# A change to a kernel

A Trainium2 kernel in Tile for eight cores. Each change is traced through the code before it is run; then its result is given, and at the end why.

## The inputs

From the reference program:

~~~python
D_MODEL = 1024
BATCH = 1
SEQ = 2048
DEPTH = 1
GDN_HEADS = 8
GDN_HEAD_DIM = 128
GDN_WIDTH = GDN_HEADS * GDN_HEAD_DIM
GDN_CONV = 4
CHUNK = 64
CONV_WIDTH = 1024
SHORT_CONV = 3
MIX_WIDTH = GDN_WIDTH + CONV_WIDTH
EPS = 1e-6
PROJ_SPLITS = (
    3 * GDN_WIDTH,
    GDN_WIDTH,
    GDN_HEADS,
    GDN_HEADS,
    CONV_WIDTH,
    CONV_WIDTH,
    CONV_WIDTH,
    CONV_WIDTH,
)
PROJ_WIDTH = sum(PROJ_SPLITS)
kernel_name = "hybrid_gdn_shortconv_block"
_drawn_inputs = setup_float32
def setup_float32(seed: int = 0) -> dict:
    key = jax.random.key(0)
    ks = jax.random.split(key, 12)
    f32 = jnp.float32
    x = jax.random.normal(ks[0], (BATCH, SEQ, D_MODEL), f32)
    norm_in_w = 1.0 + 0.02 * jax.random.normal(ks[1], (DEPTH, D_MODEL), f32)
    w_in = jax.random.normal(ks[2], (DEPTH, D_MODEL, PROJ_WIDTH), f32) * D_MODEL ** -0.5
    conv_qkv_w = jax.random.normal(ks[3], (DEPTH, GDN_CONV, 3 * GDN_WIDTH), f32) * GDN_CONV ** -0.5
    A_log = jnp.log(jax.random.uniform(ks[4], (DEPTH, GDN_HEADS), f32, minval=1.0, maxval=16.0))
    dt = jnp.exp(jax.random.uniform(ks[5], (DEPTH, GDN_HEADS), f32,
                                    minval=math.log(1e-3), maxval=math.log(1e-1)))
    dt_bias = dt + jnp.log(-jnp.expm1(-dt))
    gdn_norm_w = 1.0 + 0.02 * jax.random.normal(ks[6], (DEPTH, GDN_HEAD_DIM), f32)
    conv_w = jax.random.normal(ks[7], (DEPTH, SHORT_CONV, CONV_WIDTH), f32) * SHORT_CONV ** -0.5
    conv_b = 0.01 * jax.random.normal(ks[8], (DEPTH, CONV_WIDTH), f32)
    w_out = jax.random.normal(ks[9], (DEPTH, MIX_WIDTH, D_MODEL), f32) * MIX_WIDTH ** -0.5
    final_norm_w = 1.0 + 0.02 * jax.random.normal(ks[10], (D_MODEL,), f32)
    return {"x": x, "norm_in_w": norm_in_w, "w_in": w_in, "conv_qkv_w": conv_qkv_w,
            "A_log": A_log, "dt_bias": dt_bias, "gdn_norm_w": gdn_norm_w,
            "conv_w": conv_w, "conv_b": conv_b, "w_out": w_out,
            "final_norm_w": final_norm_w}
def setup_float32(seed=0):
    import zlib
    import numpy as np
    out = dict(_drawn_inputs(seed))
    spreads = {}
    factors = {'norm_in_w': 2.811, 'gdn_norm_w': 7.763, 'conv_b': 8.0, 'final_norm_w': 2.923}
    for name, (base, spread) in spreads.items():
        noise = np.random.default_rng([zlib.crc32(name.encode()), seed]).standard_normal(out[name].shape)
        drawn = base * np.exp(spread * noise) if base else spread * noise
        out[name] = jnp.asarray(drawn.astype(out[name].dtype))
    for name, factor in factors.items():
        out[name] = (out[name] * factor).astype(out[name].dtype)
    return out
def setup_inputs():
    return {k: jnp.asarray(v).astype(jnp.bfloat16) for k, v in setup_float32(0).items()}
~~~

## The kernel

This version passes the check below. Lines that stand in the diff are not repeated here, as marked.

~~~python
from concourse import mybir
import concourse.bass as bass
BF = mybir.dt.bfloat16
F32 = mybir.dt.float32
I32 = mybir.dt.int32
AF = mybir.ActivationFunctionType
OP = mybir.AluOpType
GROUPS = [list(range(8))]
EPS = 1e-6
def input_shard_spec():
    return {}
def bc(ap, axis, n):
    u = ap.unsqueeze(axis)
    shp = list(u.shape)
    shp[axis] = n
    return u.to_broadcast(shp)
def kernel(tc, ins, outs):
    nc = tc.nc
    out = outs[0]
    x = ins["x"][0]
    w_in = ins["w_in"][0].rearrange("(k p) c -> p k c", p=128)
    w_out = ins["w_out"][0].rearrange("(k p) c -> p k c", p=128)
    cq = ins["conv_qkv_w"][0]
    cw = ins["conv_w"][0]
    pid = nc.sync.partition_id()
    from contextlib import ExitStack
    with ExitStack() as es:
        cst = es.enter_context(tc.sbuf_pool(name="cst", bufs=1))
        big = es.enter_context(tc.sbuf_pool(name="big", bufs=4))
        wk = es.enter_context(tc.sbuf_pool(name="wk", bufs=2))
# ... lines 31 to 73 stand in the diff
        nc.vector.tensor_copy(out=ident[:], in_=identf[:])
        uincl = cst.tile([128, 128], F32, name="uincl")
        nc.vector.tensor_tensor(out=uincl[:], in0=ji[:], in1=ii[:], op=OP.is_le)
        lstr = cst.tile([128, 128], F32, name="lstr")
        nc.vector.tensor_tensor(out=lstr[:], in0=ji[:], in1=ii[:], op=OP.is_gt)
        uinb = cst.tile([128, 128], BF, name="uinb")
        nc.vector.tensor_copy(out=uinb[:], in_=uincl[:])
        ustr = cst.tile([128, 128], F32, name="ustr")
        nc.vector.tensor_tensor(out=ustr[:], in0=ji[:], in1=ii[:], op=OP.is_lt)
        xu = cst.tile([128, 128], F32, name="xu")
        nc.vector.tensor_tensor(out=xu[:], in0=xi[:], in1=ustr[:], op=OP.mult)
        onef = cst.tile([128, 128], F32, name="onef")
        nc.vector.memset(onef[:], 1.0)
        oneb = cst.tile([128, 1], BF, name="oneb")
        nc.vector.memset(oneb[:], 1.0)
        nh = cst.tile([128, 8], F32, name="nh")
# ... lines 90 to 95 stand in the diff
            nc.vector.tensor_scalar(out=t[:], in0=xu[:], scalar1=float(2 ** l), scalar2=None, op0=OP.is_ge)
            gl.append(t)
        msk = []
        for l in range(7):
            t = cst.tile([128, 128], BF, name=f"msk{l}")
            nc.vector.tensor_tensor(out=t[:], in0=gl[l][:], in1=gl[l + 1][:], op=OP.subtract)
            msk.append(t)
        E = []
        for l in range(1, 7):
# ... lines 105 to 127 stand in the diff
            nc.vector.reciprocal(out=rstd[:, h:h + 1], in_=rstd[:, h:h + 1])
            xs = wk.tile([128, 1024], BF, tag="yo", name="xs", bufs=1)
            nc.vector.tensor_scalar(out=xs[:], in0=xt[h][:], scalar1=rstd[:, h:h + 1], scalar2=None, op0=OP.mult)
            pt = ps.tile([128, 8, 128], BF, tag="g", name="pt")
            for kb in range(8):
# ... lines 133 to 143 stand in the diff
        pre = cst.tile([128, 2, 8], F32, name="pre")
        gsend = cst.tile([128, 8, 2, 2], F32, name="gsend")
        gall = cst.tile([128, 8, 2, 2], F32, name="gall")
        nc.vector.tensor_tensor(out=pre[:], in0=pg[:, :, 8:16], in1=bc(dtb[:], 1, 2), op=OP.add)
        nc.scalar.activation(out=pre[:], in_=pre[:], func=AF.Softplus)
        th = cst.tile([128, 2, 8], F32, name="th")
        nc.scalar.activation(out=th[:], in_=pg[:, :, 0:8], func=AF.Tanh, scale=0.5)
        nc.scalar.activation(out=negA[:], in_=alg[:], func=AF.Exp)
        nc.vector.tensor_scalar(out=gsend[:, :, :, 0].rearrange("p s h -> p h s"), in0=th[:], scalar1=0.5, scalar2=0.5, op0=OP.mult, op1=OP.add)
        nc.vector.scalar_tensor_tensor(out=gsend[:, :, :, 1].rearrange("p s h -> p h s"), in0=pre[:], scalar=-1.0, in1=bc(negA[:], 1, 2), op0=OP.mult, op1=OP.mult)
        with tc.collective(replica_groups=GROUPS, shared_outs=[gall[:]], sems=1, stream="gate") as cc:
# ... lines 155 to 160 stand in the diff
        nc.vector.tensor_copy(out=gv[:].rearrange("p (h r) -> p h r", h=2), in_=gall[:, :, :, 1].rearrange("p r h -> p h r"))
        pgc = ps.tile([128, 3, 16], F32, tag="g", name="pgc")
        mm(pgc[:, 0, :], uincl[:], gv[:])
        mm(pgc[:, 1, :], lstr[:], gv[:])
# ... lines 165 to 170 stand in the diff
            pd = ps.tile([128, 4, 128], F32, tag="g", name="pd")
            pe = ps.tile([128, 4, 128], F32, tag="lev", bufs=1, name="pe")
            for n in range(4):
                c = sb * 4 + n
                lg = wk.tile([128, 128], F32, name="lg")
# ... lines 176 to 297 stand in the diff
                for m in range(2):
# ... lines 299 to 306 stand in the diff
                pqm = ps.tile([128, 2, 2, 128], F32, tag="g", name="pqm")
                s2 = slice(n2 * 2, n2 * 2 + 2)
                for m in range(2):
                    n = n2 * 2 + m
# ... lines 311 to 429 stand in the diff
~~~

## The check

Each version is built for the chip and then run in the instruction-level simulator with its race detector on. The run must end, and the outputs must be finite and agree with the reference within bounds. A version can fail by a data race, a semaphore race, a deadlock, NaN or inf, wrong values, a read of memory that it has not written, or a refusal by the build. The simulator fills memory that was never written with NaN and refuses most reads of bytes that still belong to an earlier tile. Tile gives a tile its slot at its first write; tiles of one tag take their slots in the order in which the code first writes them, while other ready work may be reordered; a deadlock over slots is found when the kernel is built.

## Change 1, to the kernel above

~~~diff
--- before.py
+++ after.py
@@ -31,43 +31,37 @@
         ps = es.enter_context(tc.psum_pool(name="ps", bufs=2))
         def mm(o, l, r, start=True, stop=True, **kw):
             return nc.tensor.matmul(o, lhsT=l, rhs=r, start=start, stop=stop, **kw)
-        xt = [cst.tile([128, 1024], BF, name=f"xt{h}") for h in range(2)]
+        xt = [cst.tile([128, 1024], BF, name="xt0"), wk.tile([128, 1024], BF, tag="yt", name="xt1", bufs=1)]
         nc.sync.dma_start(out=xt[0][:], in_=x[bass.ds(pid * 128, 128), :])
         prm = cst.tile([32, 128], BF, name="prm")
         nc.vector.memset(prm[:], 0.0)
-        nc.sync.dma_start(out=prm[0:8, :], in_=ins["norm_in_w"][0].rearrange("(k p) -> k p", p=128))
+        prn = cst.tile([32, 128], BF, name="prn")
+        nc.vector.memset(prn[:], 0.0)
+        nc.scalar.dma_start(out=prn[0:8, :], in_=ins["norm_in_w"][0].rearrange("(k p) -> k p", p=128))
+        nc.scalar.dma_start(out=prn[8:9, :], in_=ins["gdn_norm_w"][:, :])
         wab = cst.tile([128, 8, 16], BF, name="wab")
-        nc.sync.dma_start(out=wab[:], in_=w_in[:, :, 4096:4112])
+        nc.scalar.dma_start(out=wab[:], in_=w_in[:, :, 4096:4112])
         dtb = cst.tile([128, 8], BF, name="dtb")
-        nc.sync.dma_start(out=dtb[:], in_=ins["dt_bias"][:, :].to_broadcast([128, 8]))
+        nc.scalar.dma_start(out=dtb[:], in_=ins["dt_bias"][:, :].to_broadcast([128, 8]))
         alg = cst.tile([128, 8], BF, name="alg")
-        nc.sync.dma_start(out=alg[:], in_=ins["A_log"][:, :].to_broadcast([128, 8]))
+        nc.scalar.dma_start(out=alg[:], in_=ins["A_log"][:, :].to_broadcast([128, 8]))
+        nc.sync.dma_start(out=xt[1][:], in_=x[bass.ds(pid * 128 + 1024, 128), :])
+        nc.sync.dma_start(out=prm[8:20, :], in_=cq[:, :].rearrange("j (b c) -> j b c", b=3)[:, :, bass.ds(pid * 128, 128)])
+        nc.sync.dma_start(out=prm[20:23, :], in_=cw[:, bass.ds(pid * 128, 128)])
+        nc.sync.dma_start(out=prm[23:24, :], in_=ins["conv_b"][:, bass.ds(pid * 128, 128)])
         COLS = [0, 1024, 2048, 3072, 6160, 5136, 4112, 7184]
         W = [cst.tile([128, 8, 128], BF, name=f"w{i}") for i in range(8)]
         def loadw(i):
-            nc.sync.dma_start(out=W[i][:], in_=w_in[:, :, bass.ds(pid * 128 + COLS[i], 128)])
+            return nc.sync.dma_start(out=W[i][:], in_=w_in[:, :, bass.ds(pid * 128 + COLS[i], 128)])
+        loadw(1)
         loadw(0)
-        loadw(1)
-        loadw(2)
-        nc.sync.dma_start(out=prm[8:20, :], in_=cq[:, :].rearrange("j (b c) -> j b c", b=3)[:, :, bass.ds(pid * 128, 128)])
-        nc.sync.dma_start(out=prm[20:23, :], in_=cw[:, bass.ds(pid * 128, 128)])
-        nc.sync.dma_start(out=prm[23:24, :], in_=ins["conv_b"][:, bass.ds(pid * 128, 128)])
-        nc.sync.dma_start(out=prm[24:25, :], in_=ins["gdn_norm_w"][:, :])
-        loadw(3)
-        nc.sync.dma_start(out=xt[1][:], in_=x[bass.ds(pid * 128 + 1024, 128), :])
-        for i in range(4, 8):
-            loadw(i)
-        fnw = cst.tile([128, 1024], BF, name="fnw")
-        nc.sync.dma_start(out=fnw[:], in_=ins["final_norm_w"][:].unsqueeze(0).to_broadcast([128, 1024]))
-        wo = cst.tile([128, 16, 1024], BF, name="wo")
-        for i in range(4):
-            nc.sync.dma_start(out=wo[:, 4 * i:4 * i + 4, :], in_=w_out[:, 4 * i:4 * i + 4, :])
         ji = cst.tile([128, 128], I32, name="ji")
         ii = cst.tile([128, 128], I32, name="ii")
         nc.gpsimd.iota(ji[:], [[0, 128]], base=0, channel_multiplier=1)
         nc.gpsimd.iota(ii[:], [[1, 128]], base=0, channel_multiplier=0)
         xi = cst.tile([128, 128], I32, name="xi")
         nc.vector.tensor_tensor(out=xi[:], in0=ji[:], in1=ii[:], op=OP.bitwise_xor)
+        pairi = cst.tile([128, 128], I32, name="pairi")
         identf = cst.tile([128, 128], F32, name="identf")
         nc.vector.tensor_tensor(out=identf[:], in0=ji[:], in1=ii[:], op=OP.is_equal)
         ident = cst.tile([128, 128], BF, name="ident")
@@ -90,6 +84,9 @@
         nc.vector.memset(nh[:], -0.5)
         epst = cst.tile([128, 1], F32, name="epst")
         nc.vector.memset(epst[:], EPS)
+        pair = cst.tile([128, 128], F32, name="pair")
+        nc.vector.tensor_single_scalar(out=pairi[:], in_=xi[:], scalar=63, op=OP.bitwise_and)
+        nc.vector.tensor_scalar(out=pair[:], in0=pairi[:], scalar1=0.0, scalar2=None, op0=OP.is_equal)
         gl = []
         for l in range(8):
             t = cst.tile([128, 128], BF, name=f"gge{l}")
@@ -105,23 +102,33 @@
             t = cst.tile([128, 4, 128], BF, name=f"E{l}")
             nc.gpsimd.tensor_copy(out=t[:], in_=bc(ident[:], 1, 4))
             E.append(t)
+        pn = ps.tile([128, 32], BF, tag="g", name="pn")
+        nc.tensor.transpose(pn[:], prn[:], ident[0:32, 0:32])
+        nw = cst.tile([128, 16], F32, name="nw")
+        nc.vector.tensor_copy(out=nw[:], in_=pn[:, 0:16])
+        gnw = nw[:, 8:9]
         pp = ps.tile([128, 32], BF, tag="g", name="pp")
         nc.tensor.transpose(pp[:], prm[:], ident[0:32, 0:32])
         par_t = cst.tile([128, 32], F32, name="par_t")
         nc.vector.tensor_copy(out=par_t[:], in_=pp[:])
-        nw = par_t[:, 0:8]
         def cqw(b, j):
             return par_t[:, 8 + j * 3 + b:9 + j * 3 + b]
         def cww(j):
             return par_t[:, 20 + j:21 + j]
         cbb = par_t[:, 23:24]
-        gnw = par_t[:, 24:25]
         ss = cst.tile([128, 2], F32, name="ss")
         rstd = cst.tile([128, 2], F32, name="rstd")
         mine = [cst.tile([128, 8, 128], BF, name=f"mine{h}") for h in range(2)]
         ev = [[big.tile([128, 8, 4, 128], BF, tag="big", name=f"ev{h}{g}") for g in range(2)] for h in range(2)]
         junk = cst.tile([128, 1024], BF, name="junk")
         pg = ps.tile([128, 2, 16], F32, tag="o", bufs=1, name="pg")
+        mine_inst = [[None, None], [None, None]]
+        def gather(h, g):
+            sl = slice(4 * g, 4 * g + 4)
+            with tc.collective(replica_groups=GROUPS, shared_outs=[ev[h][g][:]], sems=1, stream=f"ag{h}{g}") as cc:
+                (recv,) = cc.sems
+                inc = cc.remote_dma_broadcast_einops(ev[h][g][:].rearrange("p r k t -> p r (k t)"), mine[h][:, sl, :].rearrange("p k t -> p (k t)"), remote_sem=recv, repeat="R p f -> S p R f")
+                cc.wait_inc(recv, inc, acquire=[ev[h][g][:]])
         for h in range(2):
             nc.scalar.activation(out=junk[:], in_=xt[h][:], func=AF.Square, accum_out=ss[:, h:h + 1])
             nc.scalar.activation(out=rstd[:, h:h + 1], in_=ss[:, h:h + 1], func=AF.Sqrt, scale=1.0 / 1024, bias=epst[:])
@@ -133,11 +140,9 @@
                 nc.tensor.transpose(pt[:, kb, :], xs[:, kb * 128:(kb + 1) * 128], ident[:])
             for g in range(2):
                 sl = slice(4 * g, 4 * g + 4)
-                nc.vector.tensor_tensor(out=mine[h][:, sl, :], in0=pt[:, sl, :], in1=bc(nw[:, sl], 2, 128), op=OP.mult)
-                with tc.collective(replica_groups=GROUPS, shared_outs=[ev[h][g][:]], sems=1, stream=f"ag{h}{g}") as cc:
-                    (recv,) = cc.sems
-                    inc = cc.remote_dma_broadcast_einops(ev[h][g][:].rearrange("p r k t -> p r (k t)"), mine[h][:, sl, :].rearrange("p k t -> p (k t)"), remote_sem=recv, repeat="R p f -> S p R f")
-                    cc.wait_inc(recv, inc, acquire=[ev[h][g][:]])
+                mine_inst[h][g] = nc.vector.tensor_tensor(out=mine[h][:, sl, :], in0=pt[:, sl, :], in1=bc(nw[:, sl], 2, 128), op=OP.mult)
+                if h == 0:
+                    gather(h, g)
             for kb in range(8):
                 mm(pg[:, h, :], mine[h][:, kb, :], wab[:, kb, :], start=(kb == 0), stop=(kb == 7))
         negA = cst.tile([128, 8], F32, name="negA")
@@ -155,6 +160,27 @@
             (recv,) = cc.sems
             inc = cc.remote_dma_broadcast_einops(gall[:].rearrange("p r h k -> p r (h k)"), gsend[:].rearrange("p r h k -> p r (h k)"), remote_sem=recv, rearrange="R P S F -> S P R F")
             cc.wait_inc(recv, inc, acquire=[gall[:]])
+        gather(1, 0)
+        gather(1, 1)
+        def after(inst, dep):
+            tc.add_manual_dep(inst.ins, dep.ins.name, mybir.DependencyInfo(mybir.DependencyClass.Sync, mybir.DependencyReason.DATA), reason="order")
+        after(loadw(2), mine_inst[0][1])
+        loadw(3)
+        after(loadw(4), mine_inst[1][1])
+        for i in range(5, 8):
+            loadw(i)
+        fnw = cst.tile([128, 1024], BF, name="fnw")
+        nc.sync.dma_start(out=fnw[:], in_=ins["final_norm_w"][:].unsqueeze(0).to_broadcast([128, 1024]))
+        fnw2 = cst.tile([128, 512], BF, name="fnw2")
+        xr = [cst.tile([128, 512], BF, name=f"xr{q}") for q in range(2)]
+        for hf in range(2):
+            pr, sl = slice(hf * 64, hf * 64 + 64), slice(hf * 512, hf * 512 + 512)
+            nc.sync.dma_start(out=fnw2[pr, :], in_=ins["final_norm_w"][sl].unsqueeze(0).to_broadcast([64, 512]))
+            for q in range(2):
+                nc.sync.dma_start(out=xr[q][pr, :], in_=x[bass.ds(pid * 64 + 1024 + q * 512, 64), sl])
+        wo = cst.tile([128, 16, 1024], BF, name="wo")
+        for i in range(4):
+            nc.sync.dma_start(out=wo[:, 4 * i:4 * i + 4, :], in_=w_out[:, 4 * i:4 * i + 4, :])
         beta = cst.tile([128, 16], F32, name="beta")
         gv = cst.tile([128, 16], F32, name="gv")
         nc.vector.tensor_copy(out=beta[:].rearrange("p (h r) -> p h r", h=2), in_=gall[:, :, :, 0].rearrange("p r h -> p h r"))
@@ -165,6 +191,7 @@
         mm(pgc[:, 2, :], onef[:], gv[:])
         eg3 = cst.tile([128, 3, 16], F32, name="eg3")
         nc.scalar.activation(out=eg3[:], in_=pgc[:], func=AF.Exp)
+        last_exp = [None]
         DT = cst.tile([128, 16, 128], BF, name="DT")
         EGB = cst.tile([128, 16, 128], BF, name="EGB")
         for sb in range(4):
@@ -176,122 +203,160 @@
                 nc.vector.tensor_scalar(out=lg[:], in0=lstr[:], scalar1=gv[:, c:c + 1], scalar2=None, op0=OP.mult)
                 mm(pd[:, n, :], lg[:], uincl[:])
                 mm(pe[:, n, :], gv[:, c:c + 1].to_broadcast([128, 128]), uincl[:])
-            dtmp = wk.tile([128, 4, 128], BF, name="dtmp")
+            dtmp = wk.tile([128, 4, 128], BF, tag="sq", name="dtmp")
             nc.scalar.activation(out=dtmp[:], in_=pd[:], func=AF.Exp)
-            nc.scalar.activation(out=EGB[:, sb * 4:sb * 4 + 4, :], in_=pe[:], func=AF.Exp)
+            last_exp[0] = nc.scalar.activation(out=EGB[:, sb * 4:sb * 4 + 4, :], in_=pe[:], func=AF.Exp)
             nc.vector.tensor_tensor(out=DT[:, sb * 4:sb * 4 + 4, :], in0=dtmp[:], in1=bc(uinb[:], 1, 4), op=OP.mult)
         Sf = cst.tile([128, 128], F32, name="Sf")
-        mixo = [cst.tile([128, 8, 128], BF, name=f"mixo{h}") for h in range(2)]
-        mixc = [cst.tile([128, 8, 128], BF, name=f"mixc{h}") for h in range(2)]
-        allo = [cst.tile([128, 8, 128], BF, name=f"allo{h}") for h in range(2)]
-        allc = [cst.tile([128, 8, 128], BF, name=f"allc{h}") for h in range(2)]
-        def proj(blk, sb, bufs=2):
+        NT = [128, 64, 64]
+        mixo = [cst.tile([128, 8, NT[q]], BF, name=f"mixo{q}") for q in range(3)]
+        mixc = [cst.tile([128, 8, NT[q]], BF, name=f"mixc{q}") for q in range(3)]
+        allo = [cst.tile([128, 8, NT[q]], BF, name=f"allo{q}") for q in range(3)]
+        allc = [cst.tile([128, 8, NT[q]], BF, name=f"allc{q}") for q in range(3)]
+        def mixslice(m, sb):
+            if sb < 2:
+                t = m[0][:, sb * 4:sb * 4 + 4, :]
+            else:
+                t = m[sb - 1][:]
+            return t.rearrange("p s t -> p (s t)")
+        def proj(blk, sb, res):
             h, r0 = sb // 2, (sb % 2) * 4
             p = ps.tile([128, 512], F32, tag="proj", name="pj")
+            res.append(p)
             for kb in range(8):
                 mm(p[:], W[blk][:, kb, :], ev[h][kb // 4][:, r0:r0 + 4, kb % 4, :], start=(kb == 0), stop=(kb == 7))
-            return p
+                if kb % 2 == 1:
+                    yield
         prevP = [None, None, None]
+        prevC = [None]
         Sb_prev = [None]
-        def gdn(sb):
-            h = sb // 2
-            E_ = E
-            cs = slice(sb * 4, sb * 4 + 4)
-            kq = wk.tile([128, 4, 2, 128], BF, name="kq")
-            kT = wk.tile([128, 4, 128], BF, name="kT")
-            vT = wk.tile([128, 4, 128], BF, name="vT", bufs=1)
+        st = [dict() for _ in range(4)]
+        def genA(sb):
+            d = st[sb]
+            kq = d["kq"] = wk.tile([128, 4, 2, 128], BF, name="kq")
+            kT = d["kT"] = wk.tile([128, 4, 128], BF, name="kT")
+            vT = d["vT"] = wk.tile([128, 4, 128], BF, name="vT", bufs=1)
             dst = [kq[:, :, 1, :], kT[:], vT[:]]
             for b in (1, 0, 2):
-                p = proj(b, sb)
+                r = []
+                yield from proj(b, sb, r)
                 P = wk.tile([128, 515], BF, name=f"P{b}")
                 if sb == 0:
                     nc.gpsimd.memset(P[:, 0:3], 0.0)
                 else:
                     nc.gpsimd.tensor_copy(out=P[:, 0:3], in_=prevP[b][:, 512:515])
                 prevP[b] = P
-                nc.scalar.activation(out=P[:, 3:515], in_=p[:], func=AF.Copy)
+                nc.scalar.activation(out=P[:, 3:515], in_=r[0][:], func=AF.Copy)
                 t = [wk.tile([128, 512], BF, name=f"t{j}") for j in range(4)]
                 for j in range(4):
                     nc.vector.tensor_scalar(out=t[j][:], in0=P[:, j:j + 512], scalar1=cqw(b, j), scalar2=None, op0=OP.mult)
+                    if j % 2 == 1:
+                        yield
                 nc.vector.tensor_tensor(out=t[0][:], in0=t[0][:], in1=t[1][:], op=OP.add)
                 nc.vector.tensor_tensor(out=t[2][:], in0=t[2][:], in1=t[3][:], op=OP.add)
+                yield
                 nc.vector.tensor_tensor(out=t[0][:], in0=t[0][:], in1=t[2][:], op=OP.add)
-                nc.scalar.activation(out=dst[b], in_=t[0][:].rearrange("p (n t) -> p n t", n=4), func=AF.Silu)
+                act = nc.scalar.activation(out=dst[b], in_=t[0][:].rearrange("p (n t) -> p n t", n=4), func=AF.Silu)
+                if sb == 0 and b == 1:
+                    tc.add_manual_dep(act.ins, last_exp[0].ins.name, mybir.DependencyInfo(mybir.DependencyClass.NoSync, mybir.DependencyReason.DATA), reason="table")
+                yield
+        def genZ(sb):
+            r = []
+            yield from proj(3, sb, r)
+            sz = st[sb]["sz"] = wk.tile([128, 512], BF, name="sz")
+            nc.scalar.activation(out=sz[:], in_=r[0][:], func=AF.Silu)
+            yield
+        def par(t, l, odd):
+            b = 2 ** l
+            return t.rearrange("p n (m e b) -> p n m e b", e=2, b=b)[:, :, :, odd, :]
+        def genB(sb):
+            d = st[sb]
+            kq, kT, vT = d["kq"], d["kT"], d["vT"]
+            cs = slice(sb * 4, sb * 4 + 4)
             qT = kq[:, :, 1, :]
             k2 = wk.tile([128, 4, 128], BF, tag="sq", name="k2")
             q2 = wk.tile([128, 4, 128], BF, tag="sq", name="q2")
             nc.scalar.activation(out=k2[:], in_=kT[:], func=AF.Square)
-            nc.scalar.activation(out=q2[:], in_=qT, func=AF.Square)
+            nc.gpsimd.tensor_tensor(out=q2[:], in0=qT, in1=qT, op=OP.mult)
+            qd = wk.tile([128, 4, 128], BF, name="qd")
+            nc.gpsimd.tensor_tensor(out=qd[:], in0=qT, in1=EGB[:, cs, :], op=OP.mult)
+            yield
             pss = ps.tile([128, 8], F32, tag="g", name="pss")
             for n in range(4):
                 mm(pss[:, n:n + 1], k2[:, n, :], oneb[:])
                 mm(pss[:, 4 + n:5 + n], q2[:, n, :], oneb[:])
-            sk = wk.tile([128, 8], F32, name="sk")
-            nc.vector.tensor_scalar(out=sk[:], in0=pss[:], scalar1=EPS, scalar2=None, op0=OP.add)
+            sq = wk.tile([128, 4], F32, name="sq")
+            nc.vector.tensor_scalar(out=sq[:], in0=pss[:, 4:8], scalar1=EPS, scalar2=128.0 * 128.0 * EPS, op0=OP.add, op1=OP.mult)
+            sk = wk.tile([128, 4], F32, name="sk")
+            nc.vector.tensor_scalar(out=sk[:], in0=pss[:, 0:4], scalar1=EPS, scalar2=None, op0=OP.add)
             rk = wk.tile([128, 4], F32, name="rk")
-            nc.gpsimd.tensor_tensor(out=rk[:], in0=sk[:, 0:4], in1=nh[:, 0:4], op=OP.pow)
-            cv = wk.tile([128, 4], F32, name="cv")
+            nc.gpsimd.tensor_tensor(out=rk[:], in0=sk[:], in1=nh[:, 0:4], op=OP.pow)
+            vk = wk.tile([128, 4, 2, 128], BF, name="vk")
+            UAK = wk.tile([128, 4, 3, 128], BF, name="UAK")
+            yield
+            rc = wk.tile([128, 4], F32, name="rc")
+            nc.vector.reciprocal(out=rc[:], in_=sk[:])
             cn = wk.tile([128, 4], F32, name="cn")
             cnb = wk.tile([128, 4], BF, name="cnb")
             ce = wk.tile([128, 4], F32, name="ce")
+            cv = wk.tile([128, 4], F32, name="cv")
+            nc.vector.scalar_tensor_tensor(out=cnb[:], in0=rc[:], scalar=-1.0, in1=beta[:, cs], op0=OP.mult, op1=OP.mult)
+            pcb = ps.tile([128, 4, 128], F32, tag="g", name="pcb")
+            for n in range(4):
+                mm(pcb[:, n, :], cnb[:, n:n + 1].to_broadcast([128, 128]), ident[:])
+            nc.vector.scalar_tensor_tensor(out=cn[:], in0=rc[:], scalar=-1.0, in1=beta[:, cs], op0=OP.mult, op1=OP.mult)
+            nc.vector.tensor_tensor(out=ce[:], in0=cn[:], in1=eg3[:, 0, cs], op=OP.mult)
+            yield
+            nc.vector.tensor_tensor(out=kq[:, :, 0, :], in0=pcb[:], in1=kT[:], op=OP.mult)
             nc.vector.tensor_tensor(out=cv[:], in0=rk[:], in1=beta[:, cs], op=OP.mult)
-            nc.vector.scalar_tensor_tensor(out=cn[:], in0=rk[:], scalar=-1.0, in1=cv[:], op0=OP.mult, op1=OP.mult)
-            nc.vector.tensor_copy(out=cnb[:], in_=cn[:])
-            nc.vector.tensor_tensor(out=ce[:], in0=cn[:], in1=eg3[:, 0, cs], op=OP.mult)
-            ptk = ps.tile([128, 2, 4, 128], BF, tag="g", name="ptk")
-            for n in range(4):
-                nc.tensor.transpose(ptk[:, 0, n, :], kT[:, n, :], ident[:])
-            for n in range(4):
-                nc.tensor.transpose(ptk[:, 1, n, :], vT[:, n, :], ident[:])
-            vk = wk.tile([128, 4, 2, 128], BF, name="vk")
-            UAK = wk.tile([128, 4, 3, 128], BF, name="UAK")
-            nc.vector.tensor_tensor(out=UAK[:, :, 2, :], in0=ptk[:, 0], in1=bc(eg3[:, 1, cs], 2, 128), op=OP.mult)
-            nc.vector.tensor_tensor(out=vk[:, :, 1, :], in0=ptk[:, 0], in1=bc(ce[:], 2, 128), op=OP.mult)
-            nc.vector.tensor_tensor(out=vk[:, :, 0, :], in0=ptk[:, 1], in1=bc(cv[:], 2, 128), op=OP.mult)
-            pcb = ps.tile([128, 4, 128], F32, tag="g", name="pcb")
-            for n in range(4):
-                mm(pcb[:, n, :], cnb[:, n:n + 1].to_broadcast([128, 128]), ident[:])
-            nc.vector.tensor_tensor(out=kq[:, :, 0, :], in0=pcb[:], in1=kT[:], op=OP.mult)
+            yield
             for n2 in range(2):
                 pkk = ps.tile([128, 2, 2, 128], F32, tag="g", name="pkk")
                 for m in range(2):
                     n = n2 * 2 + m
                     mm(pkk[:, m], kT[:, n, :], kq[:, n])
                 nc.vector.tensor_tensor(out=UAK[:, n2 * 2:n2 * 2 + 2, 0:2, :], in0=pkk[:], in1=bc(DT[:, sb * 4 + n2 * 2:sb * 4 + n2 * 2 + 2, :], 2, 2), op=OP.mult)
-            Um = []
-            for l in range(7):
-                u = wk.tile([128, 4, 128], BF, name=f"Um{l}", bufs=1)
-                nc.gpsimd.tensor_tensor(out=u[:], in0=UAK[:, :, 0, :], in1=bc(msk[l][:], 1, 4), op=OP.mult)
-                Um.append(u)
+                yield
+            Um = [wk.tile([128, 4, 128], BF, name=f"Um{l}", bufs=1) for l in range(7)]
             R = wk.tile([128, 4, 128], BF, name="R")
             T = wk.tile([128, 4, 128], BF, name="T")
+            nc.vector.tensor_tensor(out=Um[0][:], in0=UAK[:, :, 0, :], in1=bc(msk[0][:], 1, 4), op=OP.mult)
             nc.vector.tensor_tensor(out=R[:], in0=Um[0][:], in1=bc(ident[:], 1, 4), op=OP.add)
+            for l in range(1, 7):
+                nc.gpsimd.tensor_tensor(out=Um[l][:], in0=UAK[:, :, 0, :], in1=bc(msk[l][:], 1, 4), op=OP.mult)
+            yield
             nc.vector.transpose(out=T[:].rearrange("p a b -> p (a b)"), in_=R[:].rearrange("p a b -> p (a b)"))
-            def par(t, l, odd):
-                b = 2 ** l
-                nb = 128 // (2 * b)
-                return t.rearrange("p n (m e b) -> p n m e b", e=2, b=b)[:, :, :, odd, :]
+            ptk = ps.tile([128, 2, 4, 128], BF, tag="g", name="ptk")
+            for n in range(4):
+                nc.tensor.transpose(ptk[:, 0, n, :], kT[:, n, :], ident[:])
+                nc.tensor.transpose(ptk[:, 1, n, :], vT[:, n, :], ident[:])
+            yield
+            for n in range(4):
+                nc.scalar.activation(out=UAK[:, n, 2, :], in_=ptk[:, 0, n, :], func=AF.Copy, scale=eg3[:, 1, sb * 4 + n:sb * 4 + n + 1])
+                nc.scalar.activation(out=vk[:, n, 1, :], in_=ptk[:, 0, n, :], func=AF.Copy, scale=ce[:, n:n + 1])
+                nc.scalar.activation(out=vk[:, n, 0, :], in_=ptk[:, 1, n, :], func=AF.Copy, scale=cv[:, n:n + 1])
+                if n % 2 == 1:
+                    yield
             for l in range(1, 7):
                 b = 2 ** l
                 nb = 64 // b
-                Et = E_[l - 1]
+                Et = E[l - 1]
                 pe_ = ps.tile([128, 4, nb, b], F32, tag="lev", bufs=1, name="pe_")
                 for n in range(4):
                     mm(pe_[:, n], Um[l][:, n, :], par(T[:], l, 0)[:, n])
-                idb = ident[:].rearrange("p (m e b) -> p m e b", e=2, b=b)[:, :, 0, :]
-                if nb == 1:
-                    nc.vector.tensor_tensor(out=Et[:, :, 0:64], in0=pe_[:, :, 0, :], in1=bc(ident[:, 0:64], 1, 4), op=OP.add)
-                else:
-                    for n in range(4):
-                        nc.vector.tensor_tensor(out=par(Et[:], l, 0)[:, n], in0=pe_[:, n], in1=idb, op=OP.add)
+                idb = bc(ident[:].rearrange("p (m e b) -> p m e b", e=2, b=b)[:, :, 0, :], 1, 4)
+                nc.vector.tensor_tensor(out=par(Et[:], l, 0), in0=pe_[:], in1=idb, op=OP.add)
+                yield
                 ptr = ps.tile([128, 2, 4, nb, b], F32, tag="levtr", bufs=1, name="ptr")
                 for n in range(4):
-                    mm(ptr[:, 0, n], Et[:, n, :], par(R[:], l, 1)[:, n])
                     if l < 6:
                         mm(ptr[:, 1, n], R[:, n, :], par(Et[:], l, 0)[:, n])
-                nc.scalar.activation(out=par(R[:], l, 1).rearrange("p n m b -> p (n m) b"), in_=ptr[:, 0].rearrange("p n m b -> p (n m) b"), func=AF.Copy)
+                for n in range(4):
+                    mm(ptr[:, 0, n], Et[:, n, :], par(R[:], l, 1)[:, n])
                 if l < 6:
                     nc.scalar.activation(out=par(T[:], l, 0).rearrange("p n m b -> p (n m) b"), in_=ptr[:, 1].rearrange("p n m b -> p (n m) b"), func=AF.Copy)
+                nc.scalar.activation(out=par(R[:], l, 1).rearrange("p n m b -> p (n m) b"), in_=ptr[:, 0].rearrange("p n m b -> p (n m) b"), func=AF.Copy)
+                yield
             uw = wk.tile([128, 4, 2, 128], BF, name="uw")
             for n2 in range(2):
                 puw = ps.tile([128, 2, 2, 128], F32, tag="g", name="puw")
@@ -299,8 +364,7 @@
                     n = n2 * 2 + m
                     mm(puw[:, m], R[:, n, :], vk[:, n])
                 nc.scalar.activation(out=uw[:, n2 * 2:n2 * 2 + 2], in_=puw[:], func=AF.Copy)
-            qd = wk.tile([128, 4, 128], BF, name="qd")
-            nc.vector.tensor_tensor(out=qd[:], in0=qT, in1=EGB[:, cs, :], op=OP.mult)
+                yield
             QP = wk.tile([128, 4, 128], BF, name="QP")
             MT = wk.tile([128, 4, 128], BF, name="MT")
             for n2 in range(2):
@@ -311,119 +375,169 @@
                     mm(pqm[:, m], uw[:, n, 1, :], UAK[:, n, 1:3, :])
                 nc.vector.tensor_tensor(out=QP[:, s2, :], in0=pqm[:, :, 0, :], in1=qd[:, s2, :], op=OP.add)
                 nc.scalar.activation(out=MT[:, s2, :], in_=pqm[:, :, 1, :], func=AF.Copy)
+                yield
+            d.update(sq=sq, UAK=UAK, uw=uw, QP=QP, MT=MT)
+        def genC(sb):
+            d = st[sb]
+            UAK, uw, QP, MT = d["UAK"], d["uw"], d["QP"], d["MT"]
             po = ps.tile([128, 4, 128], F32, tag="o", bufs=1, name="po")
             for n in range(4):
                 c = sb * 4 + n
                 Sb = Sb_prev[0]
+                if c < 15:
+                    pS = ps.tile([128, 128], F32, tag="S", bufs=1, name="pS")
+                    mm(pS[:], UAK[:, n, 2, :], uw[:, n, 0, :], start=True, stop=(c == 0))
+                    Sn = wk.tile([128, 128], BF, name="Sn")
+                    if c == 0:
+                        nc.vector.tensor_copy(out=Sn[:], in_=pS[:])
+                        nc.vector.tensor_copy(out=Sf[:], in_=pS[:])
+                    else:
+                        mm(pS[:], MT[:, n, :], Sb[:], start=False, stop=True)
+                        nc.vector.scalar_tensor_tensor(out=Sn[:], in0=Sf[:], scalar=eg3[:, 2, c:c + 1], in1=pS[:], op0=OP.mult, op1=OP.add)
+                        nc.vector.scalar_tensor_tensor(out=Sf[:], in0=Sf[:], scalar=eg3[:, 2, c:c + 1], in1=pS[:], op0=OP.mult, op1=OP.add)
+                    Sb_prev[0] = Sn
                 mm(po[:, n, :], uw[:, n, 0, :], UAK[:, n, 1, :], start=True, stop=(c == 0))
                 if c > 0:
                     mm(po[:, n, :], Sb[:], QP[:, n, :], start=False, stop=True)
-                if c == 15:
-                    break
-                pS = ps.tile([128, 128], F32, tag="S", bufs=1, name="pS")
-                mm(pS[:], UAK[:, n, 2, :], uw[:, n, 0, :], start=True, stop=(c == 0))
-                Sn = wk.tile([128, 128], BF, name="Sn")
-                if c == 0:
-                    nc.vector.tensor_copy(out=Sn[:], in_=pS[:])
-                    nc.vector.tensor_copy(out=Sf[:], in_=pS[:])
-                else:
-                    mm(pS[:], MT[:, n, :], Sb[:], start=False, stop=True)
-                    nc.vector.scalar_tensor_tensor(out=Sn[:], in0=Sf[:], scalar=eg3[:, 2, c:c + 1], in1=pS[:], op0=OP.mult, op1=OP.add)
-                    nc.vector.scalar_tensor_tensor(out=Sf[:], in0=Sf[:], scalar=eg3[:, 2, c:c + 1], in1=pS[:], op0=OP.mult, op1=OP.add)
-                Sb_prev[0] = Sn
-            pz = proj(3, sb)
-            sz = wk.tile([128, 4, 128], BF, name="sz")
-            nc.scalar.activation(out=sz[:].rearrange("p a b -> p (a b)"), in_=pz[:], func=AF.Silu)
+                yield
+            sz = d["sz"]
             o2 = wk.tile([128, 4, 128], BF, tag="sq", name="o2")
             nc.scalar.activation(out=o2[:], in_=po[:], func=AF.Square)
-            oz = wk.tile([128, 4, 128], BF, name="oz", bufs=1)
-            nc.vector.scalar_tensor_tensor(out=oz[:].rearrange("p a b -> p (a b)"), in0=po[:].rearrange("p a b -> p (a b)"), scalar=gnw, in1=sz[:].rearrange("p a b -> p (a b)"), op0=OP.mult, op1=OP.mult)
-            pso = ps.tile([128, 4], F32, tag="g", name="pso")
+            oz = wk.tile([128, 512], BF, name="oz", bufs=1)
+            nc.vector.scalar_tensor_tensor(out=oz[:], in0=po[:].rearrange("p a b -> p (a b)"), scalar=gnw, in1=sz[:], op0=OP.mult, op1=OP.mult)
+            yield
+            pso = ps.tile([128, 8], F32, tag="g", name="pso")
             for n in range(4):
                 mm(pso[:, n:n + 1], o2[:, n, :], oneb[:])
             mo = wk.tile([128, 4], F32, name="mo")
-            nc.vector.tensor_scalar(out=mo[:], in0=sk[:, 4:8], scalar1=128.0 * 128.0 * EPS, scalar2=None, op0=OP.mult)
-            nc.vector.tensor_tensor(out=mo[:], in0=pso[:], in1=mo[:], op=OP.add)
+            nc.vector.tensor_tensor(out=mo[:], in0=pso[:, 0:4], in1=d["sq"][:], op=OP.add)
+            yield
             ro = wk.tile([128, 4], F32, name="ro")
             nc.gpsimd.tensor_tensor(out=ro[:], in0=mo[:], in1=nh[:, 0:4], op=OP.pow)
             rob = wk.tile([128, 4], BF, name="rob")
             nc.vector.tensor_scalar(out=rob[:], in0=ro[:], scalar1=float(128.0 ** 0.5), scalar2=None, op0=OP.mult)
-            pro = ps.tile([128, 4, 128], F32, tag="g", name="pro")
-            for n in range(4):
-                mm(pro[:, n, :], rob[:, n:n + 1].to_broadcast([128, 128]), ident[:])
-            s0 = (sb % 2) * 4
-            nc.vector.tensor_tensor(out=mixo[h][:, s0:s0 + 4, :], in0=pro[:], in1=oz[:], op=OP.mult)
-        prevC = [None]
-        def convb(sb):
-            h = sb // 2
-            s0 = (sb % 2) * 4
-            ph = proj(4, sb)
+            yield
+            pro = ps.tile([128, 512], F32, tag="g", name="pro")
+            for n in range(4):
+                mm(pro[:, n * 128:n * 128 + 128], rob[:, n:n + 1].to_broadcast([128, 128]), ident[:])
+            nc.vector.tensor_tensor(out=mixslice(mixo, sb), in0=pro[:], in1=oz[:], op=OP.mult)
+            yield
+            if sb > 0:
+                a2a(allo[sb - 1], mixo[sb - 1], f"ao{sb}")
+        def genD(sb):
+            r = []
+            yield from proj(4, sb, r)
             hc = wk.tile([128, 512], BF, name="hc", bufs=1)
-            nc.scalar.activation(out=hc[:], in_=ph[:], func=AF.Copy)
-            pc = proj(5, sb)
+            nc.scalar.activation(out=hc[:], in_=r[0][:], func=AF.Copy)
+            yield from proj(5, sb, r)
             C = wk.tile([128, 514], BF, name="C")
             if sb == 0:
                 nc.gpsimd.memset(C[:, 0:2], 0.0)
             else:
                 nc.gpsimd.tensor_copy(out=C[:, 0:2], in_=prevC[0][:, 512:514])
             prevC[0] = C
-            nc.vector.tensor_tensor(out=C[:, 2:514], in0=pc[:], in1=hc[:], op=OP.mult)
-            t = [wk.tile([128, 512], BF, tag=f"t{j}", name=f"ct{j}") for j in range(3)]
+            nc.vector.tensor_tensor(out=C[:, 2:514], in0=r[1][:], in1=hc[:], op=OP.mult)
+            yield
+            t = [wk.tile([128, 512], BF, name=f"ct{j}", tag=f"t{j}") for j in range(3)]
             nc.vector.tensor_scalar(out=t[0][:], in0=C[:, 0:512], scalar1=cww(0), scalar2=cbb, op0=OP.mult, op1=OP.add)
             nc.vector.tensor_scalar(out=t[1][:], in0=C[:, 1:513], scalar1=cww(1), scalar2=None, op0=OP.mult)
+            yield
             nc.vector.tensor_scalar(out=t[2][:], in0=C[:, 2:514], scalar1=cww(2), scalar2=None, op0=OP.mult)
             nc.vector.tensor_tensor(out=t[0][:], in0=t[0][:], in1=t[1][:], op=OP.add)
+            yield
             nc.vector.tensor_tensor(out=t[0][:], in0=t[0][:], in1=t[2][:], op=OP.add)
-            pb = proj(6, sb)
+            yield from proj(6, sb, r)
             y = wk.tile([128, 512], BF, name="y", bufs=1)
-            nc.vector.tensor_tensor(out=y[:], in0=pb[:], in1=t[0][:], op=OP.mult)
-            pzc = proj(7, sb)
-            szc = wk.tile([128, 512], BF, name="szc")
-            nc.scalar.activation(out=szc[:], in_=pzc[:], func=AF.Silu)
-            nc.vector.tensor_tensor(out=mixc[h][:, s0:s0 + 4, :].rearrange("p a b -> p (a b)"), in0=y[:], in1=szc[:], op=OP.mult)
+            nc.vector.tensor_tensor(out=y[:], in0=r[2][:], in1=t[0][:], op=OP.mult)
+            yield from proj(7, sb, r)
+            szc = wk.tile([128, 512], BF, name="szc", bufs=1)
+            nc.scalar.activation(out=szc[:], in_=r[3][:], func=AF.Silu)
+            nc.vector.tensor_tensor(out=mixslice(mixc, sb), in0=y[:], in1=szc[:], op=OP.mult)
+            yield
+            if sb > 0:
+                a2a(allc[sb - 1], mixc[sb - 1], f"ac{sb}")
         def a2a(dst, src, name):
             with tc.collective(replica_groups=GROUPS, shared_outs=[dst[:]], sems=1, stream=name) as cc:
                 (recv,) = cc.sems
                 inc = cc.remote_dma_broadcast_einops(dst[:], src[:], remote_sem=recv, rearrange="R P S F -> S P R F")
                 cc.wait_inc(recv, inc, acquire=[dst[:]])
-        def outproj(h):
-            yt = wk.tile([128, 1024], F32, name="yt", bufs=1)
+        def send_out(og, yo, name):
+            with tc.collective(replica_groups=GROUPS, shared_outs=[og[:]], sems=1, stream=name) as cc:
+                (recv,) = cc.sems
+                inc = cc.remote_dma_broadcast_einops(og[:], yo, remote_sem=recv, repeat="R p f -> S p R f")
+                cc.wait_inc(recv, inc, acquire=[og[:]])
+        def rms_scale(total_ap):
+            s2 = wk.tile([128, 1], F32, name="s2")
+            nc.vector.tensor_scalar(out=s2[:], in0=total_ap, scalar1=1.0 / 1024, scalar2=EPS, op0=OP.mult, op1=OP.add)
+            s3 = wk.tile([128, 1], F32, name="s3")
+            nc.gpsimd.tensor_tensor(out=s3[:], in0=s2[:], in1=nh[:, 0:1], op=OP.pow)
+            return s3
+        def genO0():
+            yt = wk.tile([128, 1024], F32, tag="yt", name="yt", bufs=1)
             for hf in range(2):
                 p = ps.tile([128, 512], F32, tag="proj", name="pout")
                 sl = slice(hf * 512, hf * 512 + 512)
-                for r in range(8):
-                    mm(p[:], allc[h][:, r, :], wo[:, 8 + r, sl], start=(r == 0), stop=False)
-                for r in range(8):
-                    mm(p[:], allo[h][:, r, :], wo[:, r, sl], start=False, stop=(r == 7))
-                nc.vector.tensor_tensor(out=yt[:, sl], in0=p[:], in1=xt[h][:, sl], op=OP.add)
+                for r in range(16):
+                    src = allc[0] if r < 8 else allo[0]
+                    mm(p[:], src[:, r % 8, :], wo[:, (r + 8) % 16, sl], start=(r == 0), stop=(r == 15))
+                    if r % 2 == 1:
+                        yield
+                nc.vector.tensor_tensor(out=yt[:, sl], in0=p[:], in1=xt[0][:, sl], op=OP.add)
+                yield
             s1 = wk.tile([128, 1], F32, name="s1")
-            jk = junk
-            nc.scalar.activation(out=jk[:], in_=yt[:], func=AF.Square, accum_out=s1[:])
-            s2 = wk.tile([128, 1], F32, name="s2")
-            nc.vector.tensor_scalar(out=s2[:], in0=s1[:], scalar1=1.0 / 1024, scalar2=EPS, op0=OP.mult, op1=OP.add)
-            s3 = wk.tile([128, 1], F32, name="s3")
-            nc.gpsimd.tensor_tensor(out=s3[:], in0=s2[:], in1=nh[:, 0:1], op=OP.pow)
+            nc.scalar.activation(out=junk[:], in_=yt[:], func=AF.Square, accum_out=s1[:])
+            s3 = rms_scale(s1[:])
+            yield
             yo = wk.tile([128, 1024], BF, tag="yo", name="yo", bufs=1)
-            nc.vector.scalar_tensor_tensor(out=yo[:], in0=yt[:], scalar=s3[:], in1=fnw[:], op0=OP.mult, op1=OP.mult)
             for hf in range(2):
                 sl = slice(hf * 512, hf * 512 + 512)
-                og = big.tile([128, 8, 512], BF, tag="big", name=f"og{h}{hf}")
-                with tc.collective(replica_groups=GROUPS, shared_outs=[og[:]], sems=1, stream=f"og{h}{hf}") as cc:
-                    (recv,) = cc.sems
-                    inc = cc.remote_dma_broadcast_einops(og[:], yo[:, sl], remote_sem=recv, repeat="R p f -> S p R f")
-                    cc.wait_inc(recv, inc, acquire=[og[:]])
-                nc.sync.dma_start(out=out[0, h * 1024:(h + 1) * 1024, sl].rearrange("(r p) d -> p r d", p=128), in_=og[:])
-        gdn(0)
-        gdn(1)
-        a2a(allo[0], mixo[0], "ao0")
-        gdn(2)
-        gdn(3)
-        a2a(allo[1], mixo[1], "ao1")
-        convb(0)
-        convb(1)
-        a2a(allc[0], mixc[0], "ac0")
-        outproj(0)
-        convb(2)
-        convb(3)
-        a2a(allc[1], mixc[1], "ac1")
-        outproj(1)
+                nc.vector.scalar_tensor_tensor(out=yo[:, sl], in0=yt[:, sl], scalar=s3[:], in1=fnw[:, sl], op0=OP.mult, op1=OP.mult)
+                og = big.tile([128, 8, 512], BF, tag="big", name=f"og{hf}")
+                send_out(og, yo[:, sl], f"og{hf}")
+                nc.sync.dma_start(out=out[0, 0:1024, sl].rearrange("(r p) d -> p r d", p=128), in_=og[:])
+                yield
+        def genO(q):
+            p = ps.tile([128, 512], F32, tag="proj", name="pout")
+            for src, base in ((allc[q], 8), (allo[q], 0)):
+                for r in range(8):
+                    for hf in range(2):
+                        mm(p[hf * 64:hf * 64 + 64, :], src[:, r, :], wo[:, base + r, hf * 512:hf * 512 + 512], start=(base == 8 and r == 0), stop=(base == 0 and r == 7))
+                    if r % 2 == 1:
+                        yield
+            yt = wk.tile([128, 512], F32, tag="yt", name="yt2", bufs=1)
+            nc.vector.tensor_tensor(out=yt[:], in0=p[:], in1=xr[q - 1][:], op=OP.add)
+            s1 = wk.tile([128, 1], F32, name="s1")
+            nc.scalar.activation(out=junk[:, 0:512], in_=yt[:], func=AF.Square, accum_out=s1[:])
+            yield
+            pt1 = ps.tile([128, 1], F32, tag="g", name="pt1")
+            mm(pt1[:], pair[:], s1[:])
+            s3 = rms_scale(pt1[:])
+            yield
+            yo = wk.tile([128, 512], BF, tag="yo", name="yo2", bufs=1)
+            nc.vector.scalar_tensor_tensor(out=yo[:], in0=yt[:], scalar=s3[:], in1=fnw2[:], op0=OP.mult, op1=OP.mult)
+            og = big.tile([128, 8, 512], BF, tag="big", name=f"ogq{q}")
+            send_out(og, yo[:], f"ogq{q}")
+            for hf in range(2):
+                nc.sync.dma_start(out=out[0, 512 + q * 512:1024 + q * 512, hf * 512:hf * 512 + 512].rearrange("(r p) d -> p r d", p=64), in_=og[hf * 64:hf * 64 + 64, :, :])
+            yield
+        def run(*gens):
+            live = [[g, 0, n] for g, n in gens]
+            while live:
+                live.sort(key=lambda e: (e[1] + 0.5) / e[2])
+                e = live[0]
+                try:
+                    next(e[0])
+                    e[1] += 1
+                except StopIteration:
+                    live.remove(e)
+        def seq(*gs):
+            for g in gs:
+                yield from g
+        nA, nZ, nB, nC, nD, nO0, nO = 27, 5, 26, 8, 23, 21, 11
+        run((genA(0), nA))
+        run((genB(0), nB), (seq(genA(1), genZ(0), genD(0)), nA + nZ + nD))
+        run((genB(1), nB), (genC(0), nC), (seq(genA(2), genZ(1), genD(1)), nA + nZ + nD))
+        run((genB(2), nB), (genC(1), nC), (seq(genA(3), genZ(2), genD(2)), nA + nZ + nD))
+        run((genB(3), nB), (genC(2), nC), (seq(genZ(3), genD(3), genO0()), nZ + nD + nO0))
+        run((genC(3), nC), (genO(1), nO))
+        run((genO(2), nO))
~~~

### Trace

1. Hunks in diff order.
 - Loads: `xt[1]` moves to `wk` tag "yt". `prn` is new and the norm weights go there by the scalar queue; weights 2 to 7, `fnw` and `wo` load later.
 - Masks: `pairi` and `pair`.
 - Parameters: `pn` (tag "g"), `nw`, `gnw`.
 - Gathers: `gather(h, g)`, with h=1 issued after the gate collective.
 - Late loads: `after(...)`, `fnw2`, `xr`.
 - `dtmp` moves to tag "sq"; `last_exp` is recorded.
 - `mixo`, `mixc`, `allo`, `allc` become three tiles each, 128, 64 and 64 tokens.
 - `gdn` and `convb` become generators genA, genZ, genB, genC, genD. A new tile `sq` of [128, 4] F32 appears in genB and is read in genC.
 - `outproj` becomes genO0 and genO(q), and `run` interleaves the generators.

2. Loads. Is any row of `prm` unwritten? It is memset to 0.0, then rows 8:24 are loaded; rows 0:8 and 24:32 stay zero and nothing reads their columns any more. `prn` is memset as well, and rows 0:9 are loaded. `nw` copies columns 0:16, and `gnw = nw[:, 8:9]` is the gdn weight. These are written before they are read.

3. `xt[1]` in tag "yt", one slot. Its readers are the Square and the `xs` scaling for h=1. genO0 adds `xt[0]` only, and genO adds `xr[q - 1]`, so the slot is free long before `yt` is first written.

4. `pair`: (j xor i) & 63 equals 0 for i = j and for i = j xor 64. `mm(pt1[:], pair[:], s1[:])` then adds the two 512-column halves of one token. That matches `xr`, `fnw2` and the output rows, where `q`=1 writes 1024:1536 and `q`=2 writes 1536:2048.

5. PSUM: "g" 2, "lev" 1, "proj" 2, "o" 1, "S" 1, "levtr" 1 make 8 banks of 2 KiB. Among the largest tiles are `ptr` at 2*4*64*4 = 2048 bytes and `ptk` at 2*4*128*2 = 2048 bytes. The sum is exactly 8.

6. genO opens two groups in one bank, at partitions 0:64 and 64:128. Does one start clear the other's bits? The Trainium skill's PSUM page says clearing is per bank and per written 32-partition quadrant, and that groups in different quadrants are independent. The two halves share no quadrant.

7. Arithmetic. The old `cn` was -rk*rk*beta with rk = sk^-0.5; the new one is -(1/sk)*beta, the same value. `sq` = (q+EPS)*128*128*EPS is what `mo` added before. Neither alters the result.

8. Tags of the new tile. `sq = wk.tile([128, 4], F32, name="sq")` has no `tag`. A tile without `tag=` or `offset=` takes its name as tag: the list `t = [wk.tile([128, 512], BF, name=f"t{j}") ...]` relies on this, since `ct{j}` joins it by `tag=f"t{j}"`. Variable and name are both "sq" here, so either reading gives tag "sq". That is the tag of `dtmp`, `k2`, `q2` and `o2`, and `wk` has `bufs=2`. Before, those figures were stored in `sk`, under its own tag. Can two slots serve five kinds of tile?

9. Lifetimes. `k2` and `q2` end at the `pss` matmuls. `o2` ends at the `pso` matmuls. `sq` is written in genB(sb) and last read in genC(sb) by `nc.vector.tensor_tensor(out=mo[:], in0=pso[:, 0:4], in1=d["sq"][:], op=OP.add)`, which also needs `pso`, hence `o2` of the same sb.

10. First trip. Four `dtmp` tiles pass through and are released after the `DT` products. genB(0): `k2(0)` and `q2(0)` take slots 0 and 1. All eight `pss` matmuls read them and both slots come free. `sq(0)` takes one slot, say 0, and keeps it until `mo(0)`.

11. Next trip, `run((genB(1), nB), (genC(0), nC), ...)`. The sort key is (steps + 0.5)/n. genB(1) reaches `k2` and `q2` in its first step, key 0.5/26, and `sq` in its second, key 1.5/26 = 0.06. genC(0) yields after each of four chunks and writes `o2` in its fifth step, key 4.5/8 = 0.56. The code order in tag "sq" is therefore `sq(0)`, `k2(1)`, `q2(1)`, `sq(1)`, `o2(0)`.

12. Slots then. `k2(1)` takes slot 1. `q2(1)` must have slot 1 after `k2(1)`, whose matmuls interleave with those of `q2(1)` in the text. If the matmuls stay in that order, `k2` n=1 waits behind `q2` n=0, and the cycle closes there. If the ready `k2` matmuls go first, slot 1 passes to `q2(1)`, and after its matmuls to `sq(1)`. Now `sq(0)` holds slot 0 and `sq(1)` slot 1.

13. Can anything free a slot for `o2(0)`? `sq(0)` is freed by `mo(0)`, which needs `pso` from `o2(0)`. `sq(1)` is freed by `mo(1)` in genC(1). That needs `o2(1)`, whose first write comes after `o2(0)` in the same tag. Could the scheduler place `o2(0)` before `sq(1)`? First writes of one tag follow code order, so it cannot. The wait is a closed cycle on every schedule.

14. Remaining places. Tag "o" holds `pg` until the gate reads it, all before `po` of genC(0). `E` tiles are rewritten per sb with tracked accesses. `allo[sb - 1]` for sb=1 is sent after both halves of `mixo[0]` are written, sb=0 having finished first. Tag "yo" passes from `xs` to `yo` to `yo2` in sequence. In SBUF, additions are about 4 KiB and removals (`xt1`, a separate `dtmp`, one `szc`) about 5 KiB.

15. Weighing. The new loads, gathers and half-token output path hold up where printed. The one fault is the name `sq`, which puts a tile living from genB(sb) to genC(sb) in the two-slot tag that `o2` needs inside that span. It is certain on every schedule and met while slots are assigned. The forecast is a deadlock over slots, found at build.

Verdict before the run: it deadlocks (chance of passing: 4 in 100).

### Result

The version deadlocked.

~~~text
concourse.bass_interp.DeadlockException: Deadlock detected!
Tile q2_874 (needed by I-876, InstTensorTensor from kernel.py::280) is waiting for a slot of tag 'sq' of pool 'wk' (bufs=2); all of that tag's slots are held by k2_873, sq_548.
Tile vT_869 (needed by I-1056, InstActivation from kernel.py::259) is waiting for a slot of tag 'vT' (without tag= or offset=, a tile's tag is its name) of pool 'wk' (bufs=1); all of that tag's slots are held by vT_525.
Tile ogq1_2162 (needed by I-2164, InstRemoteDMABroadcastHostgenTriggerAnt from kernel.py::465) is waiting for a slot of tag 'big' of pool 'big' (bufs=4); all of that tag's slots are held by ev10_225, ev11_226, og0_2031, og1_2039.
Tile t0_1371 (needed by I-1375, InstTensorScalarPtr from kernel.py::252) is waiting for a slot of tag 't0' (without tag= or offset=, a tile's tag is its name) of pool 'wk' (bufs=2); all of that tag's slots are held by t0_1039, t0_1315.
Tile kT_1269 (needed by I-1342, InstActivation from kernel.py::259) is waiting for a slot of tag 'kT' (without tag= or offset=, a tile's tag is its name) of pool 'wk' (bufs=2); all of that tag's slots are held by kT_524, kT_868.
Tile sz_1494 (needed by I-1495, InstActivation from kernel.py::267) is waiting for a slot of tag 'sz' (without tag= or offset=, a tile's tag is its name) of pool 'wk' (bufs=2); all of that tag's slots are held by sz_1091, sz_716.
Tile ct1_1576 (needed by I-1579, InstTensorScalarPtr from kernel.py::443) is waiting for a slot of tag 't1' of pool 'wk' (bufs=2); all of that tag's slots are held by t1_1372, t1_1443.
Tile ct2_1577 (needed by I-1586, InstTensorScalarPtr from kernel.py::445) is waiting for a slot of tag 't2' of pool 'wk' (bufs=2); all of that tag's slots are held by t2_1373, t2_1444.
Tile pj_1617 (needed by I-1618, InstMatmult from kernel.py::33) is waiting for a slot of tag 'proj' of pool 'ps' (bufs=2); all of that tag's slots are held by pj_1479, pj_1589.
[cut]
~~~

## Trying a fix

Steps 8 and 12 found it. The first message line is step 12's first branch: `q2_874` waits in tag 'sq' (bufs=2) while `k2_873` and `sq_548` hold both slots. The printed remaining lines concern other tags; the message is cut. The long-lived `sq` tile needs its own tag.

~~~diff
--- before.py
+++ after.py
@@ -286,5 +286,5 @@
                 mm(pss[:, n:n + 1], k2[:, n, :], oneb[:])
                 mm(pss[:, 4 + n:5 + n], q2[:, n, :], oneb[:])
-            sq = wk.tile([128, 4], F32, name="sq")
+            sq = wk.tile([128, 4], F32, tag="sqe", name="sqe")
             nc.vector.tensor_scalar(out=sq[:], in0=pss[:, 4:8], scalar1=EPS, scalar2=128.0 * 128.0 * EPS, op0=OP.add, op1=OP.mult)
             sk = wk.tile([128, 4], F32, name="sk")
~~~

At most two `sqe` tiles live at once, since genC(sb) ends before genB(sb + 2) starts. In code order genB writes and uses `k2` and `q2` in its first two steps, before genC writes `o2`, so two 'sq' slots suffice. The new tag adds 32 bytes of data per partition before padding. Counts of the other printed tags also fit; what remains is a race or a value fault in the half-token path that the deadlock hid. Chance of passing: 83 in 100.

The patched version passed the check.

The run confirms that a separate tag for the `sq` tile removes the deadlock, and that the check finds no second fault behind it; the patched version was not run on a chip. The patch cures the fault. It adds no `add_manual_dep` and gives up no part of the change, only two small slots of `wk`. The printed code shows no other untagged name that falls into a foreign tag by accident.

## Why change 1 failed

A tile without `tag=` or `offset=` takes its name as tag, which the message states, and first writes of one tag follow code order, which is the checker's stated behaviour. `sq(0)` lives from genB(0) to genC(0), and its release depends on `o2(0)`, which comes after `k2(1)`, `q2(1)` and `sq(1)` in the same two-slot tag. Only one slot is left for those three, and `q2(1)` waits for it while `k2(1)` holds it. Had `k2(1)` and `q2(1)` passed through that slot in turn, `sq(1)` would have held it ahead of `o2(0)`. Before the change the `q2` sums plus `EPS` stood in columns 4:8 of `sk`, under a tag of its own. That `k2(1)` keeps its slot because its matmuls wait behind those of `q2(1)` is likely; the message names the holder `k2_873` but not the instruction that it still waits for.

On a chip. The build stops while the instructions are being ordered, so no program exists and nothing reaches a chip.

The trace in hindsight. Steps 8, 9 and 12 decided it, and they hold. Recounted: five kinds of tile in two slots, keys 1.5/26 = 0.06 and 4.5/8 = 0.56, eight PSUM banks.

Step 12 left two branches open. The run settled it for the first, so the slot state on which step 13 argues, with `sq(1)` in slot 1, was not reached.

The patched version keeps every line that steps 2 to 7 and 14 closed, so the check accepts the two half-bank groups of genO and the SBUF space.

To carry over. When a change gives a Tile tile a new name without `tag=`, look for that string among the pool's existing tags. If it matches, compare the tile's life with the tag's `bufs` and the order of first writes across the interleaved generators.
